# Late attention phase rescheduled: probability transposes merged per head, head 12 scores later, and the last key job's second key residual and weight-panel split moved

A Trainium2 kernel in raw Bass, reviewed for correctness before it was run.

## The reference

~~~python
import jax
import jax.numpy as jnp
from jax import lax
import numpy as np
D_MODEL = 1024
BATCH = 1
SEQ = 512
DEPTH = 2
HEAD_DIM = 64
N_HEADS_A = 8
N_HEADS_B = 8
WIDTH_A = N_HEADS_A * HEAD_DIM
WIDTH_B = N_HEADS_B * HEAD_DIM
DILATED_CONFIGS = ((128, 1), (512, 4), (2048, 16))
SEG = 128
Q_BLOCK = 128
RET_HEADS = 4
RET_QK_DIM = D_MODEL // RET_HEADS
RET_V_DIM = 2 * D_MODEL // RET_HEADS
RET_CHUNK = 128
MLP_HIDDEN = 4 * D_MODEL
RMS_EPS = 1e-6
GN_EPS = 1e-6
EVEN_IN = 3 * WIDTH_A + 3 * WIDTH_B + N_HEADS_B
ODD_IN = 6 * D_MODEL
N_EVEN = (DEPTH + 1) // 2
N_ODD = DEPTH // 2
kernel_name = "hybrid_dilated_fox_retention_trunk"
def _rms_norm(x, g):
    xf = x.astype(jnp.float32)
    y = xf * lax.rsqrt(jnp.mean(xf * xf, axis=-1, keepdims=True) + RMS_EPS)
    return (y * g.astype(jnp.float32)).astype(x.dtype)
def _split_heads(t, n):
    b, s, _ = t.shape
    return t.reshape(b, s, n, -1).transpose(0, 2, 1, 3)
def _merge_heads(t):
    b, h, s, e = t.shape
    return t.transpose(0, 2, 1, 3).reshape(b, s, h * e)
def _alibi_slopes(n):
    return 2.0 ** (-8.0 * (jnp.arange(n, dtype=jnp.float32) + 1.0) / n)
def _retention_gammas(n):
    return 1.0 - 2.0 ** (-5.0 - jnp.arange(n, dtype=jnp.float32))
def _to_streams(t, dilation, padded_len):
    b, h, s, e = t.shape
    t = jnp.pad(t, ((0, 0), (0, 0), (0, padded_len - s), (0, 0)))
    t = t.reshape(b, h, padded_len // dilation, dilation, e)
    t = jnp.swapaxes(t, 2, 3)
    return t.reshape(b, h, dilation, padded_len // (dilation * SEG), SEG, e)
def _from_streams(t, s):
    b, h, d, n, _, e = t.shape
    t = t.reshape(b, h, d, n * SEG, e)
    t = jnp.swapaxes(t, 2, 3).reshape(b, h, d * n * SEG, e)
    return t[:, :, :s]
def _dilated_branch(q, k, v, slopes, window, dilation):
    b, h, s, dh = q.shape
    n_steps = window // dilation
    span = dilation * SEG
    padded = -(-s // span) * span
    qs = _to_streams(q, dilation, padded)
    ks = _to_streams(k, dilation, padded)
    vs = _to_streams(v, dilation, padded)
    n_blk = qs.shape[3]
    prev_pad = ((0, 0), (0, 0), (0, 0), (1, 0), (0, 0), (0, 0))
    kk = jnp.concatenate([jnp.pad(ks, prev_pad)[:, :, :, :-1], ks], axis=4)
    vv = jnp.concatenate([jnp.pad(vs, prev_pad)[:, :, :, :-1], vs], axis=4)
    scores = jnp.einsum("bhrnqe,bhrnke->bhrnqk", qs, kk,
                        preferred_element_type=jnp.float32) * (dh ** -0.5)
    qi = jnp.arange(SEG)[:, None]
    ki = jnp.arange(2 * SEG)[None, :]
    steps = qi + SEG - ki
    band = (steps >= 0) & (steps <= n_steps)
    has_prev = (jnp.arange(n_blk) > 0)[:, None, None] | (ki >= SEG)[None]
    valid = band[None] & has_prev
    dist = (steps * dilation).astype(jnp.float32)
    logits = scores - slopes[None, :, None, None, None, None] * dist
    logits = jnp.where(valid, logits, -jnp.inf)
    m = jnp.max(logits, axis=-1, keepdims=True)
    p = jnp.exp(logits - m)
    den = jnp.sum(p, axis=-1, keepdims=True)
    o = jnp.einsum("bhrnqk,bhrnke->bhrnqe", p, vv.astype(jnp.float32)) / den
    lse = m + jnp.log(den)
    return _from_streams(o, s), _from_streams(lse, s)[..., 0]
def _dilated_attention(q, k, v, slopes):
    outs, lses = [], []
    for window, dilation in DILATED_CONFIGS:
        o, l = _dilated_branch(q, k, v, slopes, window, dilation)
        outs.append(o)
        lses.append(l)
    w = jax.nn.softmax(jnp.stack(lses, axis=0), axis=0)
    return jnp.einsum("gbhs,gbhse->bhse", w, jnp.stack(outs, axis=0))
def _forgetting_attention(q, k, v, log_f):
    b, h, s, dh = q.shape
    c = jnp.cumsum(log_f, axis=-1)
    nb = s // Q_BLOCK
    qb = q.reshape(b, h, nb, Q_BLOCK, dh).transpose(2, 0, 1, 3, 4)
    cb = c.reshape(b, h, nb, Q_BLOCK).transpose(2, 0, 1, 3)
    kpos = jnp.arange(s)
    vf = v.astype(jnp.float32)
    def block(args):
        i, q_i, c_i = args
        sc = jnp.einsum("bhqe,bhke->bhqk", q_i, k,
                        preferred_element_type=jnp.float32) * (dh ** -0.5)
        sc = sc + c_i[..., None] - c[:, :, None, :]
        qpos = i * Q_BLOCK + jnp.arange(Q_BLOCK)
        sc = jnp.where(kpos[None, :] <= qpos[:, None], sc, -jnp.inf)
        p = jax.nn.softmax(sc, axis=-1)
        return jnp.einsum("bhqk,bhke->bhqe", p, vf)
    o = lax.map(block, (jnp.arange(nb), qb, cb))
    return o.transpose(1, 2, 0, 3, 4).reshape(b, h, s, dh)
def _retention(q, k, v, gammas):
    b, h, s, dk = q.shape
    dv = v.shape[-1]
    C = RET_CHUNK
    n = s // C
    q = q.astype(jnp.float32)
    k = k.astype(jnp.float32) * (dk ** -0.5)
    v = v.astype(jnp.float32)
    log_g = jnp.log(gammas)
    idx = jnp.arange(C, dtype=jnp.float32)
    rel = idx[:, None] - idx[None, :]
    decay_in = jnp.where(rel >= 0, jnp.exp(log_g[:, None, None] * jnp.maximum(rel, 0.0)), 0.0)
    q_dec = jnp.exp(log_g[:, None] * (idx + 1.0))[None, :, :, None]
    k_dec = jnp.exp(log_g[:, None] * (C - 1.0 - idx))[None, :, :, None]
    chunk_dec = jnp.exp(log_g * C)[None, :, None, None]
    def chunks(t):
        return t.reshape(b, h, n, C, t.shape[-1]).transpose(2, 0, 1, 3, 4)
    def step(state, inp):
        q_i, k_i, v_i = inp
        inner = jnp.einsum("bhqd,bhkd->bhqk", q_i, k_i) * decay_in
        o = (jnp.einsum("bhqk,bhkv->bhqv", inner, v_i)
             + jnp.einsum("bhqd,bhdv->bhqv", q_i, state) * q_dec)
        state = chunk_dec * state + jnp.einsum("bhkd,bhkv->bhdv", k_i * k_dec, v_i)
        return state, o
    state0 = jnp.zeros((b, h, dk, dv), jnp.float32)
    _, o = lax.scan(step, state0, (chunks(q), chunks(k), chunks(v)))
    return o.transpose(1, 2, 0, 3, 4).reshape(b, h, s, dv)
def _even_mixer(h, w_in, b_f, w_out, slopes):
    proj = h @ w_in
    cuts = [WIDTH_A, 2 * WIDTH_A, 3 * WIDTH_A,
            3 * WIDTH_A + WIDTH_B, 3 * WIDTH_A + 2 * WIDTH_B, 3 * WIDTH_A + 3 * WIDTH_B]
    qa, ka, va, qb, kb, vb, f_logit = jnp.split(proj, cuts, axis=-1)
    oa = _dilated_attention(_split_heads(qa, N_HEADS_A), _split_heads(ka, N_HEADS_A),
                            _split_heads(va, N_HEADS_A), slopes)
    log_f = jax.nn.log_sigmoid(f_logit.astype(jnp.float32) + b_f.astype(jnp.float32))
    ob = _forgetting_attention(_split_heads(qb, N_HEADS_B), _split_heads(kb, N_HEADS_B),
                               _split_heads(vb, N_HEADS_B), jnp.swapaxes(log_f, 1, 2))
    o = jnp.concatenate([_merge_heads(oa), _merge_heads(ob)], axis=-1).astype(h.dtype)
    return o @ w_out
def _odd_mixer(h, w_in, w_out, gammas):
    proj = h @ w_in
    q, k, v, g = jnp.split(proj, [D_MODEL, 2 * D_MODEL, 4 * D_MODEL], axis=-1)
    o = _retention(_split_heads(q, RET_HEADS), _split_heads(k, RET_HEADS),
                   _split_heads(v, RET_HEADS), gammas)
    mu = jnp.mean(o, axis=-1, keepdims=True)
    var = jnp.mean(jnp.square(o - mu), axis=-1, keepdims=True)
    o = _merge_heads((o - mu) * lax.rsqrt(var + GN_EPS))
    y = (jax.nn.silu(g.astype(jnp.float32)) * o).astype(h.dtype)
    return y @ w_out
def _squared_relu_mlp(h, w1, w2):
    return jnp.square(jax.nn.relu(h @ w1)) @ w2
def setup_inputs(seed: int = 0) -> dict:
    key = jax.random.key(seed)
    ks = jax.random.split(key, 12)
    f32 = jnp.float32
    out_scale = (2.0 * DEPTH) ** -0.5
    def dense(k, shape, fan_in, scale=1.0):
        return jax.random.normal(k, shape, f32) * (scale * fan_in ** -0.5)
    return {
        "x": jax.random.normal(ks[0], (BATCH, SEQ, D_MODEL), f32),
        "norm_mix_g": 1.0 + 0.02 * jax.random.normal(ks[1], (DEPTH, D_MODEL), f32),
        "norm_ffn_g": 1.0 + 0.02 * jax.random.normal(ks[2], (DEPTH, D_MODEL), f32),
        "even_w_in": dense(ks[3], (N_EVEN, D_MODEL, EVEN_IN), D_MODEL),
        "even_b_f": 2.0 + 0.5 * jax.random.normal(ks[4], (N_EVEN, N_HEADS_B), f32),
        "even_w_out": dense(ks[5], (N_EVEN, WIDTH_A + WIDTH_B, D_MODEL), WIDTH_A + WIDTH_B, out_scale),
        "odd_w_in": dense(ks[6], (N_ODD, D_MODEL, ODD_IN), D_MODEL),
        "odd_w_out": dense(ks[7], (N_ODD, 2 * D_MODEL, D_MODEL), 2 * D_MODEL, out_scale),
        "ffn_w_in": dense(ks[8], (DEPTH, D_MODEL, MLP_HIDDEN), D_MODEL),
        "ffn_w_out": dense(ks[9], (DEPTH, MLP_HIDDEN, D_MODEL), MLP_HIDDEN, out_scale),
        "final_g": 1.0 + 0.02 * jax.random.normal(ks[10], (D_MODEL,), f32),
    }
def reference(x, norm_mix_g, norm_ffn_g, even_w_in, even_b_f, even_w_out,
              odd_w_in, odd_w_out, ffn_w_in, ffn_w_out, final_g):
    slopes = _alibi_slopes(N_HEADS_A)
    gammas = _retention_gammas(RET_HEADS)
    for layer in range(DEPTH):
        h = _rms_norm(x, norm_mix_g[layer])
        if layer % 2 == 0:
            i = layer // 2
            x = x + _even_mixer(h, even_w_in[i], even_b_f[i], even_w_out[i], slopes)
        else:
            i = layer // 2
            x = x + _odd_mixer(h, odd_w_in[i], odd_w_out[i], gammas)
        h = _rms_norm(x, norm_ffn_g[layer])
        x = x + _squared_relu_mlp(h, ffn_w_in[layer], ffn_w_out[layer])
    return _rms_norm(x, final_g)
_drawn_inputs = setup_inputs
def setup_inputs(seed=0):
    import zlib
    import numpy as np
    out = dict(_drawn_inputs(seed))
    spreads = {}
    factors = {'norm_mix_g': 3.677, 'norm_ffn_g': 3.289, 'final_g': 2.927}
    for name, (base, spread) in spreads.items():
        noise = np.random.default_rng([zlib.crc32(name.encode()), seed]).standard_normal(out[name].shape)
        drawn = base * np.exp(spread * noise) if base else spread * noise
        out[name] = jnp.asarray(drawn.astype(out[name].dtype))
    for name, factor in factors.items():
        out[name] = (out[name] * factor).astype(out[name].dtype)
    return out
~~~

## The kernel before

This version passed the check below.

Parts that the change does not touch are left out, as marked.

~~~python
from contextlib import ExitStack
import numpy as np
import concourse.bass as bass
from concourse import mybir
F32 = mybir.dt.float32
F32R = mybir.dt.float32r
BF16 = mybir.dt.bfloat16
F16 = mybir.dt.float16
ALU = mybir.AluOpType
ACT = mybir.ActivationFunctionType
P = 128
S = 512
D = 1024
TT = S // P
KT = D // P
HD = 64
WA = 512
NHEAD = 16
NFOX = 8
RH = 4
HID = 4096
CHUNKS = HID // D
EPS = 1e-6
PASSES = ((0, 0), (0, 1), (1, 0))
NEG = -1e30
BIG = 3.0e38
PAN_O = 8
JOB_O = 4 * PAN_O + 1
DEV_O = 9
A11, A12, S1, S4, S2, S3, A22 = ("A11", "A12", "S1", "S4", "S2", "S3", "A22")
B11, B21, T1, B22, T2, T3, T4 = ("B11", "B21", "T1", "B22", "T2", "T3", "T4")
FIRST = ((A11, B11), (A12, B21), (S1, T1), (S4, B22), (S2, T2), (S3, T3), (A22, T4))
SECOND = ((A11, B11), (S1, T1), (A12, B21), (S4, B22), (S2, T2), (S3, T3), (A22, T4))
VALUES = (tuple(b for _, b in FIRST), tuple(b for _, b in SECOND))
PRODUCTS = ((0, True, (-1, 6), (-1, 2), (1, 0), False),
# ... lines 36 to 41 left out
W_SLOTS = 3
A_SLOTS = 3
PAIRS = ((0, 1), (2, 3))
SECTIONS = [("mlp", s) for s in range(2 * CHUNKS)]
# ... lines 46 to 48 left out
SECTION = {section: n for n, section in enumerate(SECTIONS)}
QK_ORDER = ((A11, B11, "X"), (A12, B21, "Z"), (S1, T1, "Y"), (S2, T2, "X"), (S4, B22, "Y"), (S3, T3, "X"), (A22, T4, "X"))
QK_VALUES = tuple(value for _, value, _ in QK_ORDER)
QK_LO_BASE = (0, 4, 9, 14, 19)
# ... lines 53 to 58 left out
USES = [(*section, v) for section in SECTIONS for v in values_of(*section)]
USE = {key: n for n, key in enumerate(USES)}
PRODUCT_KEYS = [(*section, v) for section in SECTIONS if section != ("qk", 0)
                for v in (QK_VALUES if section[0] == "qk" else values_of(*section))]
PRODUCT_COUNT = {key: n for n, key in enumerate(PRODUCT_KEYS)}
SUM_COUNT = {(section, v): 16 * n + 16 for v in (T1, T2, T3, T4)
             for n, section in enumerate(x for x in SECTIONS if x != ("qk", 0) and (x != ("qk", 2) or v in (T3, T4)))}
TILES = {}
# ... lines 67 to 79 left out
LANDED = {}
# ... lines 81 to 89 left out
MLP_END_ORDER = (2, 3, 0, 1)
HT_BASE = (0, 8, 14, 22)
# ... lines 92 to 122 left out
QK_LOAD = {B11: 0, "B12": 0, B21: 1, B22: 1}
# ... lines 124 to 127 left out
OUT_ADDS = (((0, 0), (1, 0), (1, 1), (0, 1), (4, 0), (4, 1), (3, 0), (5, 0), (3, 1), (5, 1), (2, 0), (2, 1), (6, 0), (6, 1)),
            ((0, 0), (1, 0), (1, 1), (0, 1), (2, 0), (2, 1), (4, 0), (3, 0), (4, 1), (3, 1), (5, 0), (5, 1), (6, 0), (6, 1)))
OUT_BEFORE = ((-1, 2), (-1, 5), (0, 0), (0, 4), (-1, 3), (0, 1), (-1, 6))
# ... lines 131 to 134 left out
FIRST_X, FIRST_Z, FIRST_Y = 2, 0, 4
OUT_BANK = (0, 2, 4, 2, 0, 0, 0)
def sums_of(norm):
    return {1: 0, 2: 4 * (CHUNKS + 1), 3: 4 * (CHUNKS + 2)}[norm]
E_PANELS = [("v", 0), ("qk", 0), ("qk", 1), ("qk", 2), ("v", 1), ("qk", 3), ("out", 0), ("out", 1)]
GATE_JOB = 4
GATE_COLS = 32 + NFOX
def e_bank(j):
    return j if j < 4 else j % 2
def e_first_job(n):
    return 4 * n + (1 if n >= 1 else 0)
def e_job_of(pair, which):
    panel = {0: 1, 1: 2, 2: 3, 3: 5}[pair // 2]
    return e_first_job(panel) + 2 * (pair % 2) + which
def e_lev(job):
    return e_aev(job) - (4 if job < e_first_job(4) else 8)
def e_aev(job):
    return job + 1 if job < GATE_JOB else job
STEPS = {7: [(0, None, None, None)],
# ... lines 154 to 159 left out
         14: [(7, 6, 5, None)],
         15: [(8, 7, 6, 2)],
         16: [(9, 8, 7, None)],
         17: [(10, 9, None, 3)],
         18: [(11, 10, None, None)],
         21: [(None, None, 8, None)],
         22: [(12, 11, 9, None)],
         23: [(13, 12, 10, 4)],
         24: [(14, 13, 11, None), (15, 14, 12, 5)]}
LAST_KEY = 24
TAIL = [(None, 15, 13, None), (None, None, 14, 6), (None, None, 15, None), (None, None, None, 7)]
OWN = (13, 15)
COPIED_PAIRS = 0
EARLY_KT = 6
WARM_UP = 9
P_SCALE = 2.0 ** 14
UNITS = ((3,), (2,), (1, 0))
ORDER = (3, 2, 1, 0)
OFF = {3: 0, 2: 512, 1: 896, 0: 1152}
UNIT_BLOCKS = (4, 3, 3)
UNIT_AT = (0, 8 * P, 14 * P)
POOL_PANELS = range(2, 7)
def same_parts_before(h):
    if h == 0 or h == 8 or h in OWN:
        return None
    return h - 1 if h < 8 else h - 2
def early_split(j):
    return j - 1 in STEPS and STEPS[j - 1][0][0] is not None and j < LAST_KEY
def landed_count(h):
    return OWN.index(h) + 1 if h in OWN else h + 1 - sum(own < h for own in OWN)
def value_count(j):
    return j if j < 4 else j - 13
def out_bank(j):
    return {27: 2, 28: 3}.get(j, j % 2)
def value_order(h):
    return (3, 2, 1, 0) if h % 2 else (0, 1, 2, 3)
def trunk(nc, x_in, norm_mix_g, norm_ffn_g, even_w_in, even_b_f, even_w_out, odd_w_in, odd_w_out,
# ... lines 197 to 205 left out
    with ExitStack() as ctx:
        def sb(name, shape, dt=F32):
            return ctx.enter_context(nc.sbuf_tensor(name, shape, dt))
        def sem(name):
            return ctx.enter_context(nc.semaphore(name))
# ... lines 211 to 260 left out
        ROWS = (slice(0, HD), slice(HD, P))
# ... lines 262 to 283 left out
        LOW, HIGH = slice(0, 256), slice(256, 512)
        H_BLOCK = {A11: 0, A12: 1, A22: 3, S1: 4, S4: 5, S2: 6, S3: 7}
# ... lines 286 to 330 left out
        QK_SUMS = {h: {"X": (2, 3), "Y": 0, "Z": 1} if h == 2 else {"X": (0, 1), "Y": 2, "Z": 3} for h in range(1, RH)}
# ... lines 332 to 342 left out
        ATT_OFF = (0, 512, 896, 1152)
        QK_BANK = (2, 3, 0, 1)
        oT = [arena_r[:, 0:8, :], arena_r[:, 8:16, :]]
        bank = [ctx.enter_context(nc.psum_tensor(f"bank{i}", [P, 512], F32)) for i in range(5)]
        pv = ctx.enter_context(nc.psum_tensor("pv", [P, 1024], F32))
        bank += [pv[:, 0:512], pv[:, 512:1024], ctx.enter_context(nc.psum_tensor("bank7", [P, 512], F32))]
        def parts_of(h):
            if h in OWN:
                return parts_own[OWN.index(h)]
            return parts_f if h >= 8 and h % 2 == 0 else parts_r
        def turned_of(h):
            return turned_own[OWN.index(h)] if h in OWN else turned_main
        def landed(h, u):
            return (p_own if h in OWN else p_landed)[u], 16 * landed_count(h)
        def hi_of(h, u):
            return parts_of(h)[:, UNIT_AT[u]:UNIT_AT[u] + P * UNIT_BLOCKS[u]]
        def lo_of(h, u):
            o = UNIT_AT[u] + P * UNIT_BLOCKS[u]
            return parts_of(h)[:, o:o + P * UNIT_BLOCKS[u]]
        raw_landed = [sem(f"raw_landed{c}") for c in range(4)]
        hi_split = sem("hi_split")
        lo_split = sem("lo_split")
        job_done = sem("job_done")
        aev = sem("aev")
        lev = sem("lev")
        last_key = sem("last_key")
# ... lines 369 to 405 left out
        gate_exp = sem("gate_exp")
        gate_ln = sem("gate_ln")
        negc_ready = sem("negc_ready")
        negc_saved = sem("negc_saved")
        table_tmp = sem("table_tmp")
        table_ready = sem("table_ready")
        bias_landed = [sem(f"bias_landed{i}") for i in range(2)]
        score_done = sem("score_done")
        logit_ready = sem("logit_ready")
        prob_ready = sem("prob_ready")
        p_hi = sem("p_hi")
        p_lo = sem("p_lo")
        p_landed = [sem(f"p_landed{u}") for u in range(3)]
        p_own = [sem(f"p_own{u}") for u in range(3)]
        key_copied = sem("key_copied")
        value_rest = sem("value_rest")
        value_mid = sem("value_mid")
        value_last = sem("value_last")
        o_summed = sem("o_summed")
        pv_done = sem("pv_done")
        rden_ready = sem("rden_ready")
        o_norm = sem("o_norm")
        oT_done = sem("oT_done")
        oT_hi = sem("oT_hi")
        oT_lo = sem("oT_lo")
        m_landed = [sem(f"m_landed{i}") for i in range(8)]
        m_hi = sem("m_hi")
# ... lines 433 to 482 left out
        def _(sp):
            def load_x(t):
                sp.dma_start(x[:, t, :], x_tiles[t]).then_inc(x_landed[t], 16)
            def quarter(n, c, srcs):
                if n == 0:
                    pass
                else:
                    sp.wait_ge(lo_split, 4 * n + c - 3)
                for e, src in enumerate(srcs):
                    dst = raw[:, c, e, :]
                    if len(src.shape) == 3:
                        dst = dst.rearrange("p (w n) -> p w n", w=2)
                    sp.dma_start(dst, src).then_inc(raw_landed[c], 16)
            def plain(w, r0, c0):
                return [w[bass.ds(r0 + P * k, P), bass.ds(c0, 512)] for k in range(KT)]
# ... lines 498 to 503 left out
            def e_panel(n):
                kind, i = E_PANELS[n]
                if kind == "v":
                    return plain(w_even, 0, 3 * WA * i + 2 * WA)
# ... lines 508 to 514 left out
            load_x(1)
            for c in range(2, 4):
                quarter(0, c, first[2 * c:2 * c + 2])
            load_x(2)
            load_x(3)
            with nc.allow_non_contiguous_dma(reason="eight biases, one a partition"):
                for dst, src in ((causal[:, :], c_causal), (delta, c_delta), (lncount, c_lncount),
                                 (bias_f[:, :], even_b_f.rearrange("a f -> f a"))):
                    sp.dma_start(dst, src).then_inc(const_landed, 16)
            sp.dma_start(wf[:, :, :], w_even[:, 6 * WA:6 * WA + NFOX].rearrange("(k p) n -> p k n", p=P)
                         ).then_inc(wf_landed, 16)
            def turn_parts(h):
                for u in range(3):
                    sp.wait_ge(p_lo, 3 * h + u + 1)
                    if u == 0 and h:
                        sp.wait_ge(pv_done, {13: 12, 14: 13, 15: 14}.get(h, h))
                    o, n = UNIT_AT[u], 2 * UNIT_BLOCKS[u]
                    sp.dma_start_transpose(turned_of(h)[:, o:o + P * n].rearrange("p (k n) -> p k n", n=P),
                                           parts_of(h)[:, o:o + P * n]).then_inc(landed(h, u)[0], 16)
            def copy_keys(pair):
                sp.wait_ge(aev, e_aev(e_job_of(pair, 1)))
                for head, own in enumerate(ROWS):
                    sp.dma_start(k_stack[ROWS[1 - head], pair % 2, head, :].bitcast(F32),
                                 k_stack[own, pair % 2, head, :].bitcast(F32)).then_inc(key_copied, 16)
            def turn_next(steps):
                for h, g, v, _ in steps:
                    if (h, g) == (1, 0):
                        turn_parts(0)
                    if v is not None and v + 1 < NHEAD:
                        turn_parts(v + 1)
            panel(1, e_panel(1))
            panel(2, e_panel(2))
            for n in range(1, 6):
                for q in range(4):
                    j = e_first_job(n) + q
                    quarter(n + 2, q, e_panel(n + 2)[2 * q:2 * q + 2])
                    if E_PANELS[n][0] == "qk" and q % 2 and 2 * E_PANELS[n][1] + q // 2 < COPIED_PAIRS:
                        copy_keys(2 * E_PANELS[n][1] + q // 2)
                    turn_next(STEPS.get(j, []))
            turn_next(TAIL)
            sp.wait_ge(pv_done, NHEAD)
            for t in range(TT):
                load_x(t)
            def split_done(key, half):
                sp.wait_ge(m_lo, split_count(*key, half))
            def added_by(section, values, half):
                for value in values:
                    sp.wait_ge(t_made[value][half], SUM_COUNT[section, value])
            def tile_free(key, half):
                kind, n, part = key
                if (kind, n) == ("mlp", 0):
                    tile = load_tile(key)
                    if tile < 2:
                        sp.wait_ge(lo_split, 4 * (PAN_O - 1) + 2 * tile + half + 1)
                    else:
                        sp.wait_ge(job_done, JOB_O - 4)
                    return
                before = SECTIONS[SECTION[kind, n] - 1]
# ... lines 573 to 586 left out
            def block_in(key):
# ... lines 588 to 590 left out
                for half in range(2):
# ... lines 592 to 608 left out
                    src = w[r0 + 256 * half:r0 + 256 * half + 256, c0:c0 + 512].rearrange("(k p) n -> p k n", p=P)
                    sp.dma_start(dst, src).then_inc(m_landed[2 * tile + half], 16)
            for section in SECTIONS:
                for part in loads_of(*section):
                    block_in((*section, part))
            for t in range(2):
                sp.wait_ge(xn_ready, 16 + 2 * t + 1)
                sp.dma_start(out_tiles[token_tile(4, t)], xn_end[:, t, :]).then_inc(out_saved[t], 16)
            sp.wait_ge(tile_scaled, 1)
            sp.dma_start(out_tiles[token_tile(4, 2)][:, 512:D], xn_last[:, 0, 512:D]).then_inc(out_saved[0], 16)
            sp.wait_ge(first_done, 1)
            sp.dma_start(out_tiles[token_tile(4, 2)][:, 0:512], xn_last[:, 0, 0:512]).then_inc(out_saved[0], 16)
            sp.wait_ge(first_done, 2)
            sp.dma_start(out_tiles[token_tile(4, TT - 1)][:, 0:512], xn_last[:, 1, 0:512]).then_inc(out_saved[1], 16)
            sp.wait_ge(out_saved[0], 16 * 3)
            sp.wait_ge(out_saved[1], 16 * 3)
        @block.tensor
        def _(pe):
# ... lines 627 to 642 left out
            def first_stage(g, i):
# ... lines 644 to 647 left out
                if g % CHUNKS == 0:
                    if op in (S1, S4, S2, S3):
                        pe.wait_ge(hs_lo, 4 * (norm - 1) + (S1, S4, S2, S3).index(op) + 1)
                    else:
                        pe.wait_ge(hT_lo, ht_count(norm, *{A11: (1, 0), A12: (1, 1), A22: (3, 1)}[op]))
# ... lines 653 to 698 left out
            def second_stage(g, i, t, turned=None):
# ... lines 700 to 725 left out
                if (g, i, t) == (2 * CHUNKS - 1, 6, 1):
                    pe.wait_ge(last_relu, 2 * g + 2)
                    for f, cols in enumerate((LOW, HIGH)):
                        for k in range(4):
                            for n, (a, b) in enumerate(PASSES):
                                mm = pe.matmul(bank[FIRST_X + f][:, 0:256], a_ring[a_slot(g, i)][:, a, k, P * t:P * t + P],
                                               w_slots[use_slot(use)][:, b, k, cols],
# ... lines 733 to 756 left out
                mm = pe.transpose(bank[2 + k // 4][:, P * (k % 4):P * (k % 4) + P],
                                  gain_cols[:, k:k + 1].to_broadcast([P, P]), ident[:, :])
                if k % 4 == 3:
                    mm.then_inc(gain_spread, 1)
            keep_busy(3)
            def scores_unit(h, u):
                q = 3 * h + u
                ready = ((4 * h - 1), 4 * h, 4 * h + 1)[u]
                if ready > 0:
                    pe.wait_ge(logit_ready, ready)
                if u == 0:
                    pe.wait_ge(lev, e_lev(e_job_of(h // 2, 1)) + (h == NHEAD - 1))
                    if h // 2 < COPIED_PAIRS:
                        pe.wait_ge(key_copied, 32 * (h // 2 + 1))
                dst = bank[2 + q % 2]
                col = 0
                head, st = h % 2, (h // 2) % 2
                if h == 0 and u == 0:
                    pe.wait_ge(k_zeros, 4)
                for tb in UNITS[u]:
                    n = P * (tb + 1)
                    tokens = slice(P * tb, P * tb + P)
                    pe.matmul(dst[:, col:col + n], q_stack[:, st, head, tokens], k_stack[:, st, head, 0:n],
                              start=True, stop=False)
                    mm = pe.matmul(dst[:, col:col + n], q_stack[:, st, head, tokens], k_lo[st][:, head, 0:n],
                                   start=False, stop=True)
                    col += n
                mm.then_inc(score_done, 1)
            def gather_values(h):
# ... lines 786 to 788 left out
                for u in range(3):
                    pe.wait_ge(*landed(h, u))
                    block = UNIT_AT[u]
                    for tb in UNITS[u]:
                        for s in range(tb + 1):
                            hi = turned_of(h)[:, block:block + P]
                            lo = turned_of(h)[:, block + P * UNIT_BLOCKS[u]:block + P * UNIT_BLOCKS[u] + P]
                            block += P
                            pe.matmul(pv[:, 256 * tb:256 * tb + 3 * HD], hi, v_parts[:, s, h % 8, :],
# ... lines 798 to 821 left out
            def e_job_free(j):
# ... lines 823 to 829 left out
                elif p < 25:
                    pe.wait_ge(lev, e_lev(p) + (p == LAST_KEY))
                else:
                    pe.wait_ge(dev, 1 + p - 24)
# ... lines 834 to 864 left out
            def project(j, k, stat, mov):
                if k == 0:
                    e_job_free(j)
                for i, (a, b) in enumerate(PASSES):
                    mm = pe.matmul(bank[e_bank(j)][:, :], stat(k, a), mov(k, b), start=(k == 0 and i == 0),
                                   stop=(k == KT - 1 and i == 2))
# ... lines 871 to 882 left out
            def k_tile(j, k):
# ... lines 884 to 890 left out
                    out_part(j, [k])
                    return
                if q == 0 and k % 2 == 0:
                    pe.wait_ge(lo_split, 4 * n + k // 2 + 1)
                if E_PANELS[n][0] == "v":
                    project(j, k, lambda k, a: hT[a][:, k, P * q:P * q + P], lambda k, b: panel_part(w, b, k))
                else:
                    c = 256 * (q % 2) + P * (q // 2)
                    project(j, k, lambda k, a: panel_part(w, a, k)[:, c:c + P], lambda k, b: hT[b][:, k, :])
            def attention(h, g, v, pair, n):
                if n == (0 if h == 14 else 1) and v is not None:
                    gather_values(v)
                if n in (0, 3, 6) and h is not None:
                    scores_unit(h, n // 3)
                if n == 5 and pair is not None:
                    turn_output(pair)
            def beside(steps, jobs_k):
                pieces = 10 * len(steps)
                for i, (j, k) in enumerate(jobs_k):
                    k_tile(j, k)
                    for n in range(i * pieces // len(jobs_k), (i + 1) * pieces // len(jobs_k)):
                        attention(*steps[n // 10], n % 10)
            for j in range(GATE_JOB + 1, 25):
                beside(STEPS.get(j - 1, []), [(j, k) for k in range(KT)])
            last = STEPS[24]
            beside(last[0:1], [(25, 0), (25, 1), (25, 2), (25, 3)])
# ... lines 917 to 933 left out
            def qk_part(h, q, part, tokens, waits):
                use = USE["qk", h, part]
                first = QK_BANK[q]
                for k in range(4):
                    if waits:
                        w_ready(use, k)
                    for i, (a, b) in enumerate(PASSES):
                        stat = w_slots[use_slot(use)][:, a, k, P * q:P * q + P]
                        if tokens is None:
                            mov, dst = h_ops[:, part:part + 3:2, b, k, :], bank[first][:, :].rearrange("p (t n) -> p t n", t=2)
                        else:
# ... lines 945 to 1015 left out
            def value_gate(h, i, tiles=range(2)):
# ... lines 1017 to 1019 left out
                if h == 0 and op in (S1, S4, S2, S3):
                    pe.wait_ge(hs_lo, 4 + (S1, S4, S2, S3).index(op) + 1)
                for b in tiles:
                    if i == 0 and h == 0:
# ... lines 1024 to 1072 left out
            TURNS = {(0, 0, 0): 3, (0, 0, 6): 2, (0, 1, 3): 1, (1, 0, 2): 0}
# ... lines 1074 to 1134 left out
        def _(act):
            def split(n, c, slot, first_job=None):
                if first_job is not None:
                    act.wait_ge(job_done, first_job)
# ... lines 1139 to 1208 left out
            def h_sum_hi(norm, op):
                act.wait_ge(s_made, sums_of(norm) + (S1, S2, S4, S3).index(op) + 1)
                nc.scalar.activation(h_ops[:, H_BLOCK[op], 0], a_source("odd" if norm in (2, 3) else 0, op),
                                     ACT.Copy).then_inc(hs_hi, 1)
# ... lines 1213 to 1276 left out
            def operand_hi(g, i):
# ... lines 1278 to 1284 left out
                else:
                    act.wait_ge(s_made, sums_of(2 * (g // CHUNKS) + 1) + 4 * (g % CHUNKS + 1) + (S1, S2, S4, S3).index(op) + 1)
                nc.scalar.activation(a_ring[a_slot(g, i)][:, 0], a_source(1, op), ACT.Copy).then_inc(a_hi, 1)
            def mlp(g):
# ... lines 1289 to 1422 left out
            def parts_hi(g, u):
                act.wait_ge(prob_ready, 4 * g + (1, 2, 4)[u])
                if same_parts_before(g) is not None:
                    act.wait_ge(*landed(same_parts_before(g), u))
                o, n = OFF[UNITS[u][0]], P * UNIT_BLOCKS[u]
                nc.scalar.activation(hi_of(g, u), prob[:, g % 2, o:o + n], ACT.Copy, scale=P_SCALE).then_inc(p_hi, 1)
            def step(h, g, v, pair, next_split=None):
# ... lines 1430 to 1440 left out
                if h is not None:
                    exps(h, UNITS[2])
            def split_for(j):
                n = (j - 1) // 4 if j > GATE_JOB else 0
                q = j - e_first_job(n)
                split(n + 1, q, n % 2, e_first_job(n) if q == 0 else None)
            def value_second(j):
                q = value_count(j) % 4
# ... lines 1449 to 1451 left out
            for n, (kind, i) in enumerate(E_PANELS):
                for q in range(4):
                    j = e_first_job(n) + q
                    if j == LAST_KEY or early_split(j):
                        pass
                    elif n < 7:
                        split_for(j)
                    elif q < 2:
                        w_hi(0, 0, q)
                    if kind == "v" and q or n in (1, 5) and q == 0:
                        value_second(3 if n == 1 else j - 1)
                    if kind == "v":
# ... lines 1464 to 1468 left out
                        nc.scalar.activation(v_parts[:, q, :, HD:2 * HD], bank[e_bank(j)][:, :].rearrange("p (h n) -> p h n", h=NFOX),
                                             ACT.Copy).then_inc(aev, 1)
                    if kind == "qk":
                        pair, which = 2 * i + q // 2, q % 2
                        act.wait_ge(job_done, j + 1)
                        if pair >= 2:
                            act.wait_ge(score_done, 6 * (pair - 1))
                        st, src = pair % 2, bank[j % 2]
                        for head, own in enumerate(ROWS):
                            if which == 0:
                                last = nc.scalar.activation(q_stack[own, st, head, :], src[own, :], ACT.Copy,
                                                            scale=HD ** -0.5)
                            else:
                                for rows in ROWS if pair >= COPIED_PAIRS else (own,):
                                    last = nc.scalar.activation(k_stack[rows, st, head, :], src[own, :], ACT.Copy)
                                if j == LAST_KEY and head == 0:
                                    last.then_inc(last_key, 1)
                        last.then_inc(aev, 1)
                        if j == LAST_KEY:
                            split(n + 1, q, n % 2)
                    for st in STEPS.get(j, []):
                        step(*st, j + 1 if early_split(j + 1) else None)
                if n == 0:
                    act.wait_ge(job_done, GATE_JOB + 1)
                    nc.scalar.activation(gate[:, 2, :], bank[GATE_JOB % 2][32:GATE_COLS, :], ACT.Copy
                                         ).then_inc(gate_low, 1)
                    act.wait_ge(gate_abs, 1)
                    nc.scalar.activation(gate[:, 2, :], gate[:, 1, :], ACT.Exp, scale=-1.0).then_inc(gate_exp, 1)
                    act.wait_ge(gate_exp, 1)
                    nc.scalar.activation(gate[:, 1, :], gate[:, 2, :], ACT.Ln, bias=1.0).then_inc(gate_ln, 1)
                if n == 5:
                    for st in TAIL:
                        step(*st)
            norm_tiles(1)
            for g in range(CHUNKS):
# ... lines 1504 to 1549 left out
            def out_operand_hi(p, i):
# ... lines 1551 to 1561 left out
                else:
                    act.wait_ge(os_made, 4 * p + (S1, S2, S4, S3).index(op) + 1)
                nc.scalar.activation(out_ring[i % 3][0], a_source("out", op), ACT.Copy).then_inc(oa_hi, 1)
            def third_part_hi():
# ... lines 1566 to 1693 left out
        def _(dve):
            def split(n, c, slot):
                dve.wait_ge(hi_split, 4 * n + c + 1)
                nc.vector.tensor_tensor(panel_quarter(slot, 1, c), raw[:, c], panel_quarter(slot, 0, c).bitcast(F32),
# ... lines 1698 to 1829 left out
            def logits(h, u):
# ... lines 1831 to 1835 left out
                if h >= 2:
                    dve.wait_ge(p_lo, 3 * (h - 2) + u + 1)
                dve.wait_ge(score_done, 3 * h + u + 1)
                col = 0
# ... lines 1840 to 1852 left out
            def parts_lo(g, u):
                dve.wait_ge(p_hi, 3 * g + u + 1)
                o, n = OFF[UNITS[u][0]], P * UNIT_BLOCKS[u]
                nc.vector.scalar_tensor_tensor(out=lo_of(g, u), in0=prob[:, g % 2, o:o + n], scalar=P_SCALE, in1=hi_of(g, u),
                                               op0=ALU.mult, op1=ALU.subtract).then_inc(p_lo, 1)
            def value_sum(h):
                pair = h // 2
# ... lines 1860 to 1878 left out
            def output_lo(pair):
                dve.wait_ge(oT_hi, pair + 1)
                nc.vector.scalar_tensor_tensor(out=oT[1][:, pair, :], in0=bank[7][:, :], scalar=P_SCALE ** -1,
                                               in1=oT[0][:, pair, :].bitcast(F32), op0=ALU.mult,
                                               op1=ALU.subtract).then_inc(oT_lo, 1)
            def key_lo(j, head):
                st, src = (2 * E_PANELS[5][1] + (j - e_first_job(5)) // 2) % 2, bank[j % 2]
                own = ROWS[head]
                done = nc.vector.tensor_tensor(k_lo[st][own, head, :], src[own, :], k_stack[own, st, head, :].bitcast(F32),
                                               ALU.subtract)
                done.then_inc(lev, 1)
            def step(h, g, v, pair):
                if h is not None:
                    logits(h, 0)
                if g is not None:
                    for u in range(3):
                        parts_lo(g, u)
                if v is not None:
                    value_sum(v)
                if h is not None:
                    logits(h, 1)
                    logits(h, 2)
                if pair is not None:
                    output_lo(pair)
            def value_rest_of(j):
                c = value_count(j)
                dve.wait_ge(aev, e_aev(j))
                if c == 4:
                    dve.wait_ge(oT_done, 3)
                elif c:
                    dve.wait_ge(value_last, c)
                nc.vector.tensor_tensor(v_rest[c // 4].rearrange("p (h n) -> p h n", h=NFOX),
                                        bank[e_bank(j)][:, :].rearrange("p (h n) -> p h n", h=NFOX),
                                        v_parts[:, c % 4, :, HD:2 * HD], ALU.subtract).then_inc(value_rest, 1)
            for n, (kind, i) in enumerate(E_PANELS):
                for q in range(4):
                    j = e_first_job(n) + q
                    if j == LAST_KEY:
                        dve.wait_ge(last_key, 1)
                        key_lo(j, 0)
                        dve.wait_ge(aev, e_aev(j))
                        key_lo(j, 1)
                        for st in STEPS[j]:
                            step(*st)
                        continue
                    if kind != "out" and n + 1 not in POOL_PANELS:
                        split(n + 1, q, n % 2)
                    if kind == "v":
                        value_rest_of(j)
                    if kind == "qk":
                        pair, which = 2 * i + q // 2, q % 2
                        dve.wait_ge(aev, e_aev(j))
                        st, src = pair % 2, bank[j % 2]
                        for head, own in enumerate(ROWS):
                            if which == 0:
                                last = nc.vector.scalar_tensor_tensor(
                                    out=q_stack[ROWS[1 - head], st, head, :], in0=src[own, :], scalar=HD ** -0.5,
                                    in1=q_stack[own, st, head, :].bitcast(F32), op0=ALU.mult, op1=ALU.subtract)
                            else:
                                last = nc.vector.tensor_tensor(k_lo[st][own, head, :], src[own, :],
                                                               k_stack[own, st, head, :].bitcast(F32), ALU.subtract)
                        last.then_inc(lev, 1)
                    if kind == "out":
# ... lines 1942 to 1944 left out
                        if n < 7:
                            if q == 0:
                                dve.wait_ge(lo_split, 4 * 7)
                            split(n + 1, q, n % 2)
                        elif q < 2:
                            w_lo(0, 0, q)
# ... lines 1951 to 1996 left out
            def h_sum_lo(norm, op):
                dve.wait_ge(hs_hi, 4 * (norm - 1) + (S1, S4, S2, S3).index(op) + 1)
                nc.vector.tensor_tensor(h_ops[:, H_BLOCK[op], 1], a_source("odd" if norm in (2, 3) else 0, op),
                                        h_ops[:, H_BLOCK[op], 0].bitcast(F32), ALU.subtract).then_inc(hs_lo, 1)
# ... lines 2001 to 2490 left out
        def _(pool):
# ... lines 2492 to 2508 left out
            for n, (st, head) in enumerate(((0, 0), (0, 1), (1, 0), (1, 1))):
                nc.gpsimd.memset(k_lo[st][ROWS[1 - head], head, :].bitcast(F32), 0.0).then_inc(k_zeros, 1)
                pool.wait_ge(k_zeros, n + 1)
            def value_third(c):
# ... lines 2513 to 2515 left out
            def bias_table(h):
# ... lines 2517 to 2525 left out
                nc.gpsimd.tensor_tensor(table[:, h % 2, :], table[:, h % 2, :], lncount,
                                        ALU.add).then_inc(table_ready, 1)
            def split_lo(n, c):
                pool.wait_ge(hi_split, 4 * n + c + 1)
                pool.wait_ge(lo_split, 4 * n + c)
                nc.gpsimd.tensor_tensor(panel_quarter((n + 1) % 2, 1, c), raw[:, c],
                                        panel_quarter((n + 1) % 2, 0, c).bitcast(F32), ALU.subtract).then_inc(lo_split, 1)
            def mask(h, tb, dst=None):
                own = table[:, h % 2, P * tb:P * tb + P]
                nc.gpsimd.tensor_tensor(own if dst is None else dst, own, causal[:, :], ALU.add).then_inc(mask_made, 1)
            def first_masks(h):
                pool.wait_ge(bias_landed[h % 2], 16 * ((h - 8) // 2 + 1))
# ... lines 2538 to 2577 left out
            bias_table(8)
            split_lo(4, 2)
            normalise(2)
            first_masks(8)
            bias_table(9)
            later_masks(8)
            split_lo(4, 3)
            first_masks(9)
            bias_table(10)
            later_masks(9)
            split_lo(5, 0)
            normalise(3)
            first_masks(10)
            bias_table(11)
            later_masks(10)
            split_lo(5, 1)
            value_third(4)
            first_masks(11)
            bias_table(12)
            later_masks(11)
            split_lo(5, 2)
            value_third(5)
            bias_table(13)
            first_masks(12)
            split_lo(5, 3)
            value_third(6)
            split_lo(6, 0)
            value_third(7)
            split_lo(6, 1)
            later_masks(12)
            split_lo(6, 2)
            first_masks(13)
            bias_table(14)
            normalise(4)
            later_masks(13)
            first_masks(14)
            bias_table(15)
            split_lo(6, 3)
            later_masks(14)
            normalise(5)
            first_masks(15)
            later_masks(15)
            normalise(6)
            pool.wait_ge(score_done, 3 * NHEAD)
            load_gain(1)
            def add_tile(value, half, dst, src):
                part = slice(1024 * half, 1024 * half + 1024)
                pool.dma_start(raws[dst][:, part], raws[src][:, part], accum_op=ALU.add).then_inc(t_made[value][half], 16)
            def add_columns(n, value, half, dst, src):
                (to, to_cols), (of, of_cols) = qk_source(n, dst), qk_source(n, src)
                k = slice(2 * half, 2 * half + 2)
                to, of = (raws[tile].rearrange("p (k n) -> p k n", k=4)[:, k, cols] for tile, cols in ((to, to_cols), (of, of_cols)))
                pool.dma_start(to, of, accum_op=ALU.add).then_inc(t_made[value][half], 16)
            def qk_weight_sum(n, value):
                for half in range(2):
# ... lines 2633 to 2724 left out
_INS = ["x", "norm_mix_g", "norm_ffn_g", "even_w_in", "even_b_f", "even_w_out", "odd_w_in", "odd_w_out",
# ... lines 2726 to 2740 left out
def kernel(**inputs):
# ... lines 2742 to 2745 left out
    for name, a in [(n, inputs[n]) for n in _INS] + list(constants().items()):
        a = np.ascontiguousarray(a)
        arrays[f"in_{name}"] = a
        args.append(nc.dram_tensor(f"in_{name}", a.shape, mybir.dt.from_np(a.dtype), kind="ExternalInput").ap())
    args.append(nc.dram_tensor("out_0", (1, S, D), F32, kind="ExternalOutput").ap())
    negc_dram = nc.dram_tensor("negc_dram", (NFOX, S), F32, kind="Internal").ap()
# ... lines 2752 to 2755 left out
~~~

## The change

The change shortens the critical path through the last attention heads of the even layer. The DMA transposes for units 1 and 2 of each head become one transfer with one semaphore, and the unused key-copy path is removed. Scores of head 12 are issued later between projection tiles. Work not needed at once is pushed back: the second key residual goes behind the first logits of head 14, and the last quarter of weight panel 6 is split after the attention steps of job 24 and after the remaining masks.

~~~diff
--- before.py
+++ after.py
@@ -168,9 +168,8 @@
          24: [(14, 13, 11, None), (15, 14, 12, 5)]}
 LAST_KEY = 24
 TAIL = [(None, 15, 13, None), (None, None, 14, 6), (None, None, 15, None), (None, None, None, 7)]
 OWN = (13, 15)
-COPIED_PAIRS = 0
 EARLY_KT = 6
 WARM_UP = 9
 P_SCALE = 2.0 ** 14
 UNITS = ((3,), (2,), (1, 0))
@@ -178,8 +177,10 @@
 OFF = {3: 0, 2: 512, 1: 896, 0: 1152}
 UNIT_BLOCKS = (4, 3, 3)
 UNIT_AT = (0, 8 * P, 14 * P)
 POOL_PANELS = range(2, 7)
+TURNS = ((0,), (1, 2))
+TURN_OF = {u: d for d, units in enumerate(TURNS) for u in units}
 def same_parts_before(h):
     if h == 0 or h == 8 or h in OWN:
         return None
     return h - 1 if h < 8 else h - 2
@@ -352,9 +353,9 @@
             return parts_f if h >= 8 and h % 2 == 0 else parts_r
         def turned_of(h):
             return turned_own[OWN.index(h)] if h in OWN else turned_main
         def landed(h, u):
-            return (p_own if h in OWN else p_landed)[u], 16 * landed_count(h)
+            return (p_own if h in OWN else p_landed)[TURN_OF[u]], 16 * landed_count(h)
         def hi_of(h, u):
             return parts_of(h)[:, UNIT_AT[u]:UNIT_AT[u] + P * UNIT_BLOCKS[u]]
         def lo_of(h, u):
             o = UNIT_AT[u] + P * UNIT_BLOCKS[u]
@@ -414,11 +415,10 @@
         logit_ready = sem("logit_ready")
         prob_ready = sem("prob_ready")
         p_hi = sem("p_hi")
         p_lo = sem("p_lo")
-        p_landed = [sem(f"p_landed{u}") for u in range(3)]
-        p_own = [sem(f"p_own{u}") for u in range(3)]
-        key_copied = sem("key_copied")
+        p_landed = [sem(f"p_landed{d}") for d in range(len(TURNS))]
+        p_own = [sem(f"p_own{d}") for d in range(len(TURNS))]
         value_rest = sem("value_rest")
         value_mid = sem("value_mid")
         value_last = sem("value_last")
         o_summed = sem("o_summed")
@@ -523,20 +523,15 @@
                     sp.dma_start(dst, src).then_inc(const_landed, 16)
             sp.dma_start(wf[:, :, :], w_even[:, 6 * WA:6 * WA + NFOX].rearrange("(k p) n -> p k n", p=P)
                          ).then_inc(wf_landed, 16)
             def turn_parts(h):
-                for u in range(3):
-                    sp.wait_ge(p_lo, 3 * h + u + 1)
-                    if u == 0 and h:
+                for units in TURNS:
+                    sp.wait_ge(p_lo, 3 * h + units[-1] + 1)
+                    if units[0] == 0 and h:
                         sp.wait_ge(pv_done, {13: 12, 14: 13, 15: 14}.get(h, h))
-                    o, n = UNIT_AT[u], 2 * UNIT_BLOCKS[u]
+                    o, n = UNIT_AT[units[0]], 2 * sum(UNIT_BLOCKS[u] for u in units)
                     sp.dma_start_transpose(turned_of(h)[:, o:o + P * n].rearrange("p (k n) -> p k n", n=P),
-                                           parts_of(h)[:, o:o + P * n]).then_inc(landed(h, u)[0], 16)
-            def copy_keys(pair):
-                sp.wait_ge(aev, e_aev(e_job_of(pair, 1)))
-                for head, own in enumerate(ROWS):
-                    sp.dma_start(k_stack[ROWS[1 - head], pair % 2, head, :].bitcast(F32),
-                                 k_stack[own, pair % 2, head, :].bitcast(F32)).then_inc(key_copied, 16)
+                                           parts_of(h)[:, o:o + P * n]).then_inc(landed(h, units[0])[0], 16)
             def turn_next(steps):
                 for h, g, v, _ in steps:
                     if (h, g) == (1, 0):
                         turn_parts(0)
@@ -547,10 +542,8 @@
             for n in range(1, 6):
                 for q in range(4):
                     j = e_first_job(n) + q
                     quarter(n + 2, q, e_panel(n + 2)[2 * q:2 * q + 2])
-                    if E_PANELS[n][0] == "qk" and q % 2 and 2 * E_PANELS[n][1] + q // 2 < COPIED_PAIRS:
-                        copy_keys(2 * E_PANELS[n][1] + q // 2)
                     turn_next(STEPS.get(j, []))
             turn_next(TAIL)
             sp.wait_ge(pv_done, NHEAD)
             for t in range(TT):
@@ -765,10 +758,8 @@
                 if ready > 0:
                     pe.wait_ge(logit_ready, ready)
                 if u == 0:
                     pe.wait_ge(lev, e_lev(e_job_of(h // 2, 1)) + (h == NHEAD - 1))
-                    if h // 2 < COPIED_PAIRS:
-                        pe.wait_ge(key_copied, 32 * (h // 2 + 1))
                 dst = bank[2 + q % 2]
                 col = 0
                 head, st = h % 2, (h // 2) % 2
                 if h == 0 and u == 0:
@@ -899,10 +890,11 @@
                     project(j, k, lambda k, a: panel_part(w, a, k)[:, c:c + P], lambda k, b: hT[b][:, k, :])
             def attention(h, g, v, pair, n):
                 if n == (0 if h == 14 else 1) and v is not None:
                     gather_values(v)
-                if n in (0, 3, 6) and h is not None:
-                    scores_unit(h, n // 3)
+                at = (4, 6, 8) if h == 12 else (0, 3, 6)
+                if n in at and h is not None:
+                    scores_unit(h, at.index(n))
                 if n == 5 and pair is not None:
                     turn_output(pair)
             def beside(steps, jobs_k):
                 pieces = 10 * len(steps)
@@ -1478,17 +1470,17 @@
                             if which == 0:
                                 last = nc.scalar.activation(q_stack[own, st, head, :], src[own, :], ACT.Copy,
                                                             scale=HD ** -0.5)
                             else:
-                                for rows in ROWS if pair >= COPIED_PAIRS else (own,):
+                                for rows in ROWS:
                                     last = nc.scalar.activation(k_stack[rows, st, head, :], src[own, :], ACT.Copy)
                                 if j == LAST_KEY and head == 0:
                                     last.then_inc(last_key, 1)
                         last.then_inc(aev, 1)
-                        if j == LAST_KEY:
-                            split(n + 1, q, n % 2)
                     for st in STEPS.get(j, []):
                         step(*st, j + 1 if early_split(j + 1) else None)
+                    if j == LAST_KEY:
+                        split_for(j)
                 if n == 0:
                     act.wait_ge(job_done, GATE_JOB + 1)
                     nc.scalar.activation(gate[:, 2, :], bank[GATE_JOB % 2][32:GATE_COLS, :], ACT.Copy
                                          ).then_inc(gate_low, 1)
@@ -1889,8 +1881,11 @@
                 done.then_inc(lev, 1)
             def step(h, g, v, pair):
                 if h is not None:
                     logits(h, 0)
+                if h == 14:
+                    dve.wait_ge(aev, e_aev(LAST_KEY))
+                    key_lo(LAST_KEY, 1)
                 if g is not None:
                     for u in range(3):
                         parts_lo(g, u)
                 if v is not None:
@@ -1915,10 +1910,8 @@
                     j = e_first_job(n) + q
                     if j == LAST_KEY:
                         dve.wait_ge(last_key, 1)
                         key_lo(j, 0)
-                        dve.wait_ge(aev, e_aev(j))
-                        key_lo(j, 1)
                         for st in STEPS[j]:
                             step(*st)
                         continue
                     if kind != "out" and n + 1 not in POOL_PANELS:
@@ -2611,13 +2604,13 @@
             normalise(4)
             later_masks(13)
             first_masks(14)
             bias_table(15)
-            split_lo(6, 3)
             later_masks(14)
             normalise(5)
             first_masks(15)
             later_masks(15)
+            split_lo(6, 3)
             normalise(6)
             pool.wait_ge(score_done, 3 * NHEAD)
             load_gain(1)
             def add_tile(value, half, dst, src):
~~~

## The check

The check is the build for the chip, then a run in the instruction-level simulator with its race detector on. The run must end, and the outputs must be finite and agree with the reference within bounds. The ways it can end:

A. it passes
B. a data race: two accesses to the same memory (SBUF, PSUM or DRAM) that nothing orders, a PSUM bank conflict among them
C. a semaphore race: a wait that different increments can meet, or an increment or clear that is not ordered with a wait and can change what the wait sees
D. deadlock or hang: instructions wait on each other for ever, whether the build finds the cycle, the simulator stops, or the run times out
E. NaN or inf turns up in an output or on the way
F. wrong values: finite, but they differ from the reference by more than the check allows
G. a read of memory that was never written or still holds another tile's data, or an access out of bounds
H. the build refuses the kernel: no space, an operand or instruction that the hardware rules do not allow, or a check of the builder such as low-precision accumulation
I. the chip stops the program with an error

## The review, before the run

**Most doubtful: the late split of panel 6, quarter 3.**

ACT used to run `split(n + 1, q, n % 2)` at `LAST_KEY` before the steps. It now runs `split_for(j)` after both steps of `STEPS[24]`. For j = 24, `split_for` gives n = 23 // 4 = 5 and q = 24 - 21 = 3, so it is the same `split(6, 3, 1)`. `early_split(25)` and `early_split(24)` are false, since both need `j < LAST_KEY`, so no other call issues it. `hi_split` therefore reaches 28 only after ACT finishes `step(14, 13, 11, None)` and `step(15, 14, 12, 5)`.

What depends on that count:
- Pool: `split_lo(6, 3)` waits `hi_split` >= 4·6+3+1 = 28 and raises `lo_split` from 27 to 28. DVE's panel 7 splits first wait `lo_split` >= 28, so nothing else supplies that increment.
- SP: at n = 5, q = 3 (j = 24), `quarter(7, 3)` runs `sp.wait_ge(lo_split, 4 * n + c - 3)`, which is 28. It reloads `raw[:, 3]`, so the wait is needed. `turn_next(STEPS.get(j, []))` stands behind it in the same queue.
- `turn_next(STEPS[24])` sees v = 11 and v = 12, so it issues `turn_parts(12)` and `turn_parts(13)`. `STEPS[23]` ends at v = 10, hence `turn_parts(11)`. Head 12's transpose is issued nowhere earlier.

What ACT needs inside the second step: g = 14, so `parts_hi(14, u)`. `same_parts_before(14)` is 12, because 14 is neither 8 nor in `OWN` and h >= 8 gives h - 2. The wait is `landed(12, u)`: `p_landed[TURN_OF[u]]` >= 16·13 = 208. Thirteen increments means `turn_parts(0)` to `turn_parts(12)`.

The cycle is closed:
1. ACT in `parts_hi(14, 0)` waits for head 12's transpose.
2. SP has not issued it, because it is held at `lo_split` >= 28.
3. Pool is held at `hi_split` >= 28.
4. ACT would raise that only after this step.

The body of ACT's `step` is partly left out. However, g = 14 occurs only in that step, and DVE's `parts_lo(14, u)` waits `p_hi` >= 43 to 45, so ACT's half must be there. PE stalls too: `gather_values(12)` waits the same landing. In the old order the split preceded the steps, so SP got past its wait.

**Checked and found safe.**
- Merged transposes: units 1 and 2 start at 8·P and 14·P with six blocks each, so columns 1024 to 2559 are contiguous and k = 12. The wait `p_lo` >= 3h+3 covers both units.
- Landing counts: one increment of 16 per head per semaphore. Heads 13 and 15 count on `p_own`. The `pv_done` wait still guards `turned_of(h)`.
- The `TURNS` dictionary in the tensor block is local to that function. SP's `turn_parts` sees the module tuple, and `landed` uses `TURN_OF`.
- `COPIED_PAIRS` was 0, so its removal changes no emitted instruction.
- `key_lo(24, 1)`: `aev` is raised before ACT's steps. Head 14 needs `lev` >= 16, which `key_lo(24, 0)` supplies. Head 15 needs 17, which the moved call supplies after `logits(14, 0)`.
- Head 12 scores at pieces 4, 6, 8: the unit order, `bank[2 + q % 2]` and the `logit_ready` wait are unchanged. `gather_values(9)` already preceded two of these units.
- Pool's masks for head 15 come before the moved split, so exps of heads 14 and 15 do not themselves wait on it.
- PE needs `lo_split` 28 only for k = 6 and 7 of the output panel. That makes the delay look harmless from the matmul side; the `raw` reload on SP is the consumer that breaks.
- Numerics and layouts are untouched.

Chances: A 4%, B 1%, C 1%, D 92%, E 0%, F 1%, G 0%, H 1%, I 0%.

Forecast: D

## The result

The version deadlocked.

~~~text
DeadlockException: Deadlock detected!
simulate(): machine quiescent with 45 timeline(s) still parked — deadlock:
  core 0 I-12453: parked on SemWait { wait: SyncWait { sync_type: semaphore, id: 162, ant_name: Some("p_hi"), wait_mode: sem_ge_imm, wait_value: Some(43), wait_reg: None }, receive_overhead_ns: 7 }
  core 0 I-12455: parked on DeviceAcquire { device: Engine { engine: DVE, component: WAIT_STAGE }, role: OTHER, parts: DeviceParts { mask: 65535, mode: 0 } }
  core 0 I-12457: parked on DeviceAcquire { device: Engine { engine: DVE, component: WAIT_STAGE }, role: OTHER, parts: DeviceParts { mask: 65535, mode: 0 } }
  core 0 I-12459: parked on DeviceAcquire { device: Engine { engine: DVE, component: WAIT_STAGE }, role: OTHER, parts: DeviceParts { mask: 65535, mode: 0 } }
  core 0 I-14849: parked on SemWait { wait: SyncWait { sync_type: semaphore, id: 160, ant_name: Some("logit_ready"), wait_mode: sem_ge_imm, wait_value: Some(62), wait_reg: None }, receive_overhead_ns: 35 }
  core 0 I-14851: parked on DeviceAcquire { device: Engine { engine: Pool, component: WAIT_STAGE }, role: OTHER, parts: DeviceParts { mask: 65535, mode: 0 } }
  core 0 I-2147: parked on DeviceAcquire { device: Engine { engine: PE, component: WAIT_STAGE }, role: OTHER, parts: DeviceParts { mask: 65535, mode: 0 } }
  core 0 I-2147: parked on SemWait { wait: SyncWait { sync_type: semaphore, id: 164, ant_name: Some("p_landed0"), wait_mode: sem_ge_imm, wait_value: Some(208), wait_reg: None }, receive_overhead_ns: 29 }
  core 0 I-2148: parked on DeviceAcquire { device: Engine { engine: PE, component: WAIT_STAGE }, role: OTHER, parts: DeviceParts { mask: 65535, mode: 0 } }
  core 0 I-2149: parked on DeviceAcquire { device: Engine { engine: PE, component: WAIT_STAGE }, role: OTHER, parts: DeviceParts { mask: 65535, mode: 0 } }
  core 0 I-2150: parked on DeviceAcquire { device: Engine { engine: PE, component: WAIT_STAGE }, role: OTHER, parts: DeviceParts { mask: 65535, mode: 0 } }
  core 0 I-2151: parked on DeviceAcquire { device: Engine { engine: PE, component: WAIT_STAGE }, role: OTHER, parts: DeviceParts { mask: 65535, mode: 0 } }
  core 0 I-2152: parked on DeviceAcquire { device: Engine { engine: PE, component: WAIT_STAGE }, role: OTHER, parts: DeviceParts { mask: 65535, mode: 0 } }
  core 0 I-2153: parked on DeviceAcquire { device: Engine { engine: PE, component: WAIT_STAGE }, role: OTHER, parts: DeviceParts { mask: 65535, mode: 0 } }
  core 0 I-2154: parked on DeviceAcquire { device: Engine { engine: PE, component: WAIT_STAGE }, role: OTHER, parts: DeviceParts { mask: 65535, mode: 0 } }
[cut]
~~~

## The repair

A later version passed the same check. Against the failing version:

~~~diff
--- before.py
+++ after.py
@@ -536,21 +536,23 @@
                     if (h, g) == (1, 0):
                         turn_parts(0)
                     if v is not None and v + 1 < NHEAD:
                         turn_parts(v + 1)
             panel(1, e_panel(1))
             panel(2, e_panel(2))
             for n in range(1, 6):
                 for q in range(4):
                     j = e_first_job(n) + q
-                    quarter(n + 2, q, e_panel(n + 2)[2 * q:2 * q + 2])
+                    if j != LAST_KEY:
+                        quarter(n + 2, q, e_panel(n + 2)[2 * q:2 * q + 2])
                     turn_next(STEPS.get(j, []))
             turn_next(TAIL)
+            quarter(7, 3, e_panel(7)[6:8])
             sp.wait_ge(pv_done, NHEAD)
             for t in range(TT):
                 load_x(t)
             def split_done(key, half):
                 sp.wait_ge(m_lo, split_count(*key, half))
             def added_by(section, values, half):
                 for value in values:
                     sp.wait_ge(t_made[value][half], SUM_COUNT[section, value])
             def tile_free(key, half):
~~~

## Why

The fault is a circular wait. SP's last panel load stands in front of a transpose, and two producers of the value that load waits for were moved behind work that needs the transpose.

**Places in code order**
- SP at j = 24 runs `quarter(n + 2, q, ...)` first. With n = 5 and q = 3 it is quarter 3 of panel 7, whose wait `4 * n + c - 3` is `lo_split` >= 28. `turn_next(STEPS.get(j, []))` comes after it. That call issues `turn_parts(12)`, since `STEPS[24]` starts with v = 11.
- Pool raises `lo_split` to 28 only in `split_lo(6, 3)`. The change put this behind `later_masks(15)`.
- `split_lo(6, 3)` waits `hi_split` >= 28. ACT raises that in `split_for(j)`, now behind both steps of job 24.
- The second of these steps has g = 14. `parts_hi(14, 0)` waits `landed(12, 0)`, which is `p_landed0` >= 16·13 = 208, so it needs head 12's transpose.
- DVE's `step(15, 14, 12, 5)` runs `logits(15, 0)`, then `parts_lo(14, 0..2)`, then `value_sum(12)`, then `logits(15, 1)`.

**Two cycles, one per move**
1. ACT waits for SP's transpose of head 12. SP waits for `lo_split` 28 from Pool's `split_lo(6, 3)`. That needs `hi_split` 28, which ACT gives only after the step it is stuck in.
2. DVE's `parts_lo(14, 0)` waits for ACT's `p_hi` 43, and ACT waits for SP. SP waits for Pool, and Pool waits for `logit_ready` 62 before it reaches `split_lo(6, 3)`. By PE's `ready` values and the (1, 2, 4) of `parts_hi`, the count grows by four a head, one of them for each of units 0 and 1 (the increments are in lines left out), so 62 = 60 + 2 is read as `logits(15, 1)`. That stands behind `parts_lo(14, 0)` on DVE.

**The report**
- `p_hi` 43 = 3·14 + 1 is DVE in `parts_lo(14, 0)`. The other DVE entries queue behind it.
- `p_landed0` 208, with PE entries queued behind it, is `gather_values(12)`.
- `logit_ready` 62 is followed by an entry waiting for Pool's wait stage, so it is read here as Pool's. PE's printed waits on that semaphore end at 61.

With `p_hi` below 43, ACT has not left its step, so `split_lo(6, 3)` has not run and Pool's wait lies before it. `later_masks(15)` is the likely place; its body is not shown. Pool was therefore caught in cycle 2 and had not yet reached the `hi_split` wait of cycle 1.

By the code and this reading of the report, putting back only ACT's order leaves cycle 2, and putting back only Pool's leaves cycle 1 (neither was run).

**The repair**
`if j != LAST_KEY:` removes the blocking load from in front of `turn_next`. `quarter(7, 3, e_panel(7)[6:8])` issues the same load after `turn_next(TAIL)`, so all transposes precede it. Both cycles share SP's edge, so both open. Head 12 lands, ACT gets through `parts_hi(14, u)`, `logits(15, 1)` runs, Pool reaches the split, ACT leaves its steps, `lo_split` becomes 28, and SP loads.

The wait that protects `raw[:, 3]` is kept, so this is a cure. The load's consumer, ACT's split for job 28, comes after TAIL on ACT, so the later issue closes no new cycle through that split, and the repaired version passed. Both delayed splits stay as the change left them.

The merged transposes, the `COPIED_PAIRS` removal, head 12's score positions and the moved `key_lo` are untouched by the repair, and neither cycle needs any of them.

**Not settled**
The list is cut, so the parked entries of SP and ACT are not seen. Their places follow from the code.

## On a chip

The fault would hang a chip too: the waits are the kernel's own semaphore waits in in-order instruction streams, and no timing can satisfy them. This rests on the code and on the Trainium skill page "Debugging Trainium Hangs", which lists an unsatisfiable set of semaphore waits as a cause of kernel hangs; no chip run is shown.

## The review in hindsight

The review was right about the letter and about the edge that the repair cuts. The deciding step was to compute SP's wait at j = 24 as 28 and to notice that `turn_next(STEPS.get(j, []))` "stands behind it in the same queue". It then tied head 12's missing transpose to ACT's `landed(12, u)` wait of 208, the very number PE reports.

One step has a real flaw: "Pool is held at `hi_split` >= 28". The report, read as above, has Pool stopped earlier, at `logit_ready` 62. The review looked at the Pool move in one direction only: "Pool's masks for head 15 come before the moved split, so exps of heads 14 and 15 do not themselves wait on it". It did not ask what the split now waits for by standing behind those masks. The wait itself is in lines left out, so its value could not be read. Still, the new place behind head 15's masks is printed, and so is DVE's order of `parts_lo(14, u)` before `logits(15, 1)`.

The review thus treated the ACT move as the cause and missed that the Pool move closes a second cycle through the same SP wait.

## What to carry to other kernels

When an increment is moved later in one engine's stream, list every waiter on that count, DMA queues included, and look at what stands behind each waiter in its own queue. Here the matmuls could afford the delay, but a buffer reload on SP could not, because a transpose needed sooner was queued behind it. When two engines' instructions move in one change, trace each move alone as well as both together: each may close its own cycle. Here a repair at the edge they share opened both.
